# A change to a kernel

A Trainium2 kernel in Tile for eight cores. Each change is traced through the code before it is run; then its result is given, and at the end why.

## The inputs

From the reference program:

~~~python
D_MODEL = 1024
BATCH = 1
SEQ = 1024
DEPTH = 1
EPS = 1e-6
DN_HEADS = 8
DN_DK = 128
DN_DV = 128
DN_QK_WIDTH = DN_HEADS * DN_DK
DN_WIDTH = DN_HEADS * DN_DV
CONV_K = 4
CHUNK = 64
DIL_CONFIGS = ((128, 1), (512, 4), (2048, 16))
HEADS_PER_GROUP = 4
ATTN_HEADS = HEADS_PER_GROUP * len(DIL_CONFIGS)
ATTN_HEAD_DIM = 64
ATTN_WIDTH = ATTN_HEADS * ATTN_HEAD_DIM
ATTN_BLOCK = 128
IN_SPLITS = (DN_QK_WIDTH, DN_QK_WIDTH, DN_WIDTH, DN_WIDTH, DN_HEADS, DN_HEADS,
             ATTN_WIDTH, ATTN_WIDTH, ATTN_WIDTH, ATTN_WIDTH, D_MODEL, D_MODEL)
N_IN = sum(IN_SPLITS)
kernel_name = "hybrid_gated_deltanet_dilated_attn_block"
_drawn_inputs = setup_float32
def setup_float32(seed: int = 0) -> dict:
    key = jax.random.key(0)
    ks = jax.random.split(key, 16)
    f32 = jnp.float32
    d = D_MODEL
    x = jax.random.normal(ks[0], (BATCH, SEQ, d), f32)
    c = jax.random.normal(ks[1], (BATCH, d), f32)
    norm_w = 1.0 + 0.02 * jax.random.normal(ks[2], (DEPTH, d), f32)
    ada_w = jax.random.normal(ks[3], (DEPTH, d, 3 * d), f32) * d ** -0.5
    ada_b = 0.01 * jax.random.normal(ks[4], (DEPTH, 3 * d), f32)
    w_in = jax.random.normal(ks[5], (DEPTH, d, N_IN), f32) * d ** -0.5
    conv_w = jax.random.normal(ks[6], (DEPTH, CONV_K, 2 * DN_QK_WIDTH + DN_WIDTH), f32) * CONV_K ** -0.5
    a_log = jnp.log(jax.random.uniform(ks[7], (DEPTH, DN_HEADS), f32, 1.0, 16.0))
    dt = jnp.exp(jax.random.uniform(ks[8], (DEPTH, DN_HEADS), f32, np.log(1e-3), np.log(1e-1)))
    dt_bias = dt + jnp.log(-jnp.expm1(-dt))
    dn_norm_w = 1.0 + 0.02 * jax.random.normal(ks[9], (DEPTH, DN_DV), f32)
    w_proj_a = jax.random.normal(ks[10], (DEPTH, DN_WIDTH, d), f32) * DN_WIDTH ** -0.5
    w_proj_b = jax.random.normal(ks[11], (DEPTH, ATTN_WIDTH, d), f32) * ATTN_WIDTH ** -0.5
    w_out = jax.random.normal(ks[12], (DEPTH, d, d), f32) * d ** -0.5
    final_norm_w = 1.0 + 0.02 * jax.random.normal(ks[13], (d,), f32)
    return {"x": x, "c": c, "norm_w": norm_w, "ada_w": ada_w, "ada_b": ada_b, "w_in": w_in,
            "conv_w": conv_w, "a_log": a_log, "dt_bias": dt_bias, "dn_norm_w": dn_norm_w,
            "w_proj_a": w_proj_a, "w_proj_b": w_proj_b, "w_out": w_out, "final_norm_w": final_norm_w}
def setup_float32(seed=0):
    import zlib
    import numpy as np
    out = dict(_drawn_inputs(seed))
    spreads = {}
    factors = {'norm_w': 6.119, 'ada_b': 7.57, 'dn_norm_w': 22.413, 'final_norm_w': 7.445}
    for name, (base, spread) in spreads.items():
        noise = np.random.default_rng([zlib.crc32(name.encode()), seed]).standard_normal(out[name].shape)
        drawn = base * np.exp(spread * noise) if base else spread * noise
        out[name] = __import__('jax').numpy.asarray(drawn.astype(out[name].dtype))
    for name, factor in factors.items():
        out[name] = (out[name] * factor).astype(out[name].dtype)
    return out
def setup_inputs():
    return {k: jnp.asarray(v).astype(jnp.bfloat16) for k, v in setup_float32(0).items()}
~~~

## The kernel

This version passes the check below.

~~~python
import numpy as np
import ml_dtypes
from concourse import mybir, bass
from concourse.libnrt import PhysicalAddress
from concourse.replica_groups import get_dma_mask_from_physical, logical_to_physical_core_id
bf = mybir.dt.bfloat16
f32 = mybir.dt.float32
AF = mybir.ActivationFunctionType
OP = mybir.AluOpType
X = mybir.AxisListType.X
CORES = ("core_a", "core_b", "hbm")
GROUPS = [list(range(8))]
NEG = -1.0e30
def input_shard_spec():
    return {"ada_w": (None, None, CORES), "ada_b": (None, CORES)}
def _constants():
    s = np.arange(128)[:, None]
    i = np.arange(128)[None, :]
    eye = (s == i)
    le = (s <= i)
    gt = (s > i)
    def sib(m):
        return (s // m == i // m) & (s % m < m // 2) & (i % m >= m // 2)
    blocks = [eye, le, gt, -1.0 * gt, s // 2 == i // 2, np.ones((128, 128))] + [sib(m) for m in (16, 32, 64, 128)]
    blocks += [(sib(m).T)[:, np.arange(128) % m < m // 2] for m in (4, 8)]
    cst = np.concatenate([b.astype(np.float32) for b in blocks], axis=1)
    same = (s % 4) == (i % 4)
    low = i <= s
    up = i >= s
    am = [np.where(m, 0.0, NEG) for m in (up, low, same, same & low)]
    cst = np.concatenate([cst] + am, axis=1).astype(ml_dtypes.bfloat16)
    perm = [(s == 64 * h + i // 2) & (i % 2 == r) for h in range(2) for r in range(2)]
    perm += [(s // 2 == i % 64) & (i // 64 == h) & (s % 2 == r) for r in range(2) for h in range(2)]
    cst = np.concatenate([cst] + perm, axis=1).astype(ml_dtypes.bfloat16)
    x = np.arange(384)[None, :]
    per = []
    for p in range(2):
        d = 2 * s + p + 128 - x
        per.append(np.where((d >= 0) & (d <= 128), 0.0, NEG))
    per = np.concatenate(per, axis=0).astype(ml_dtypes.bfloat16)
    sel = np.concatenate([s < 64, s >= 64], axis=0).astype(np.float32)
    return cst, per, sel
def to_rank0(arm):
    r = arm.logical % 8
    base = arm.logical - r
    dst = logical_to_physical_core_id(base, 0)
    masks = [get_dma_mask_from_physical(logical_to_physical_core_id(base + q, 0), dst) for q in range(8)]
    return r, PhysicalAddress.from_phys(dst), masks
def kernel(tc, ins, outs):
    nc = tc.nc
    out = outs[0]
    V, A, G, T = nc.vector, nc.scalar, nc.gpsimd, nc.tensor
    pid = nc.partition_id()
    cst_np, per_np, sel_np = _constants()
    cst_d = nc.inline_tensor(cst_np, name="cst_tab")
    per_d = nc.inline_tensor(per_np, name="per_tab")
    sel_d = nc.inline_tensor(sel_np, name="sel_tab")
    par = pid % 2
    jh = pid // 2
    w_in = ins["w_in"]
    from contextlib import ExitStack
    with ExitStack() as es:
        P = es.enter_context(tc.sbuf_pool(name="sb", bufs=1))
        PSD = es.enter_context(tc.psum_pool(name="psd", bufs=3))
        PSF = es.enter_context(tc.psum_pool(name="psf", bufs=2))
        PA = es.enter_context(tc.psum_pool(name="pa", bufs=3))
        share = {"rhsb": "ada", "Mn": "wdn1", "MT": "raw1", "MoT5": "dgx", "AT": "ksq", "Qe": "Yf0", "Sst": "wdn1",
                 "osq": "raw1", "ozw": "MoT2", "rst": "MoT3", "yT": "dgx", "glI": "wdn0", "qd": "wdn2", "aT": "raw0", "qsq": "raw2",
                 "t1": "wdn2", "pxs": "Yf3", "mgT": "wdn0", "xf": "UW", "ybn": "dcw", "xown": "wdn3", "z2": "Yf2"}
        def sb(shape, dt, name):
            return P.tile(shape, dt, name=name, tag=share.get(name, name))
        def psd(shape=(128, 512), dt=f32):
            return PSD.tile(list(shape), dt, name="pd", tag="pd")
        def psf(shape=(128, 512), dt=f32):
            return PSF.tile(list(shape), dt, name="pf", tag="pf")
        def pa(shape=(128, 512), dt=f32):
            return PA.tile(list(shape), dt, name="pa_", tag="pa_")
        def dma(out_, in_):
            nc.sync.dma_start(out=out_, in_=in_)
        A.preload_act_table(AF.Silu)
        crow = sb([8, 128], bf, "crow")
        dma(crow[:], ins["c"][0, :].rearrange("(k p) -> k p", p=128))
        idt = sb([128, 128], bf, "idt")
        dma(idt[:], cst_d[:, 0:128])
        ada = sb([128, 8, 384], bf, "ada")
        sm = sb([11, 128], bf, "sm")
        smc = sb([13, 128], bf, "smc")
        xx = [sb([128, 4, 1024], bf, f"xx{i}") for i in range(2)]
        def xt(r):
            return xx[r // 4][:, r % 4, :]
        def xload(*rs):
            for r in rs:
                dma(xt(r), ins["x"][0, r * 128:(r + 1) * 128, :])
        xload(0, 1, 2)
        dma(sm[0:3, :], ins["ada_b"][0, :].rearrange("(k p) -> k p", p=128))
        for q in range(2):
            dma(ada[:, 4 * q:4 * q + 4, :], ins["ada_w"][0, 512 * q:512 * q + 512, :].rearrange("(k p) n -> p k n", p=128))
        dma(sm[3:11, :], ins["norm_w"][0, :].rearrange("(k p) -> k p", p=128))
        xload(3)
        for n, o in enumerate((0, 1024, 2048)):
            dma(smc[4 * n:4 + 4 * n, :], ins["conv_w"][0, :, bass.ds(pid * 128 + o, 128)])
        dma(smc[12:13, :], ins["dn_norm_w"][0:1, :])
        xload(4, 5)
        pt = psd((128, 8), bf)
        T.transpose(pt[:], crow[:], idt[0:8, 0:8])
        sc = sb([128, 8], bf, "sc")
        start = ExitStack()
        start.enter_context(tc.manual_schedule(engines={mybir.EngineType.Activation, mybir.EngineType.DVE}))
        silu_c = A.activation(sc[:], pt[:], AF.Silu)
        A.preload_act_table_set("natural_log_exp_and_others")
        eps = sb([128, 2], f32, "eps")
        V.memset(eps[:, 0:1], 1e-6)
        V.memset(eps[:, 1:2], 4 * 0.016384e-6)
        ssx = sb([128, 8], f32, "ssx")
        rsx = sb([128, 8], f32, "rsx")
        def stat(r, eng):
            jk = P.tile([128, 1024], bf, name="jk", tag="pT", bufs=3)
            if eng is A:
                A.activation(jk[:], xt(r), AF.Square, accum_out=ssx[:, r:r + 1])
            else:
                V.scalar_tensor_tensor(jk[:], in0=xt(r), scalar=1.0, in1=xt(r), op0=OP.mult, op1=OP.mult, accum_out=ssx[:, r:r + 1])
        stat(0, A)
        stat(1, V)
        stat(2, A)
        pt = psd((128, 11), bf)
        T.transpose(pt[:], sm[:], idt[0:11, 0:11])
        tm = sb([128, 11], f32, "tm")
        V.tensor_copy(tm[:], pt[:])
        nw = tm[:, 3:11]
        pm = psd()
        for k in range(8):
            for b in range(3):
                lastM = T.matmul(pm[:, 4 * k + b:4 * k + b + 1], lhsT=ada[:, k, b * 128:(b + 1) * 128], rhs=sc[:, k:k + 1], start=True, stop=True)
        warm = pa()
        with tc.issue_after(lastM.ins):
            for _ in range(25):
                T.matmul(warm[:, 0:128], lhsT=idt[:], rhs=idt[:], start=True, stop=True)
        mmine = sb([128, 3], f32, "mmine")
        V.tensor_reduce(mmine[:], pm[:, 0:32].rearrange("p (k b) -> p b k", b=4)[:, 0:3, :], op=OP.add, axis=X)
        V.tensor_tensor(mmine[:], mmine[:], tm[:, 0:3], op=OP.add)
        mod = sb([128, 8, 3], f32, "mod")
        with tc.collective(replica_groups=GROUPS, shared_outs=[mod[:]], sems=1) as cc:
            inc = cc.remote_dma_broadcast_einops(mod[:], mmine[:], remote_sem=cc.sems[0], repeat="R p f -> S p R f")
            cc.wait_inc(cc.sems[0], inc, acquire=[mod[:]])
        V.tensor_copy(xx[1][:, 2:4, 0:3], mmine[:].unsqueeze(1).to_broadcast([128, 2, 3]))
        xload(6, 7)
        wdn = [sb([128, 8, 128], bf, f"wdn{i}") for i in range(4)]
        def wslice(tl, off):
            dma(tl, w_in[0, :, bass.ds(off, tl.shape[-1])].rearrange("(k p) n -> p k n", p=128))
        wslice(wdn[1][:], pid * 128 + 1024)
        wba = sb([128, 8, 2], bf, "wba")
        wslice(wba[:, :, 0:1], pid + 4096)
        wslice(wba[:, :, 1:2], pid + 4104)
        wat = sb([128, 8, 6, 128], bf, "wat")
        QO, KO, VO, ZO = 4112, 4880, 5648, 6416
        order = [(QO, 1), (QO, 2), (QO, 0), (ZO, 0), (ZO, 1), (ZO, 2), (KO, 1), (KO, 2), (VO, 1), (VO, 2), (KO, 0), (VO, 0)]
        jodd = jh % 2
        swap = {2: ZO - QO, 3: QO - ZO, 10: VO - KO, 11: KO - VO}
        def wat_load(n):
            o, g = order[n]
            off = jh * 64 + (o + g * 256)
            if n in swap:
                off = off + jodd * swap[n]
            wslice(wat[:, :, n // 2, (n % 2) * 64:(n % 2) * 64 + 64], off)
        wat_load(10)
        wat_load(11)
        alog = sb([128, 2], bf, "alog")
        dma(alog[:, 0:1], ins["a_log"][0, bass.ds(pid, 1)].partition_broadcast(128))
        dma(alog[:, 1:2], ins["dt_bias"][0, bass.ds(pid, 1)].partition_broadcast(128))
        cst = sb([128, 23 * 128], bf, "cst")
        dma(cst[:], cst_d[:, :])
        def C(n):
            return cst[:, n * 128:(n + 1) * 128]
        ident, tri_le, gt, ngt, bd2, ones = idt[:], C(1), C(2), C(3), C(4), C(5)
        sibm = [None, None, C(6), C(7), C(8), C(9)]
        half = [cst[:, 1280:1344], cst[:, 1344:1408]]
        am12 = cst[:, 11 * 128:15 * 128]
        perm = cst[:, 15 * 128:23 * 128].rearrange("p (k x y n) -> p k x y n", k=2, x=2, y=2)
        wslice(wdn[2][:], pid * 128 + 2048)
        for n in (0, 1, 6, 7, 2, 3):
            wat_load(n)
        pmask = sb([128, 384], bf, "pmask")
        dma(pmask[:], per_d[bass.ds(par * 128, 128), :])
        q0sel = sb([128, 1], f32, "q0sel")
        dma(q0sel[:], sel_d[bass.ds(jodd * 128, 128), :])
        for n in (8, 9, 4, 5):
            wat_load(n)
        wslice(wdn[3][:], pid * 128 + 3072)
        wslice(wdn[0][:], pid * 128)
        wgg = sb([128, 2, 8, 128], bf, "wgg")
        wslice(wgg[:, 0], pid * 128 + 7184)
        wslice(wgg[:, 1], pid * 128 + 8208)
        wpa = sb([128, 8, 1024], bf, "wpa")
        wbA = sb([128, 4, 1024], bf, "wbA")
        wbB = sb([128, 2, 1024], bf, "wbB")
        wpb = ins["w_proj_b"]
        for q in range(4):
            dma(wpa[:, 2 * q:2 * q + 2, :], ins["w_proj_a"][0, 256 * q:256 * q + 256, :].rearrange("(k p) n -> p k n", p=128))
        dma(wbA[0:64, :, :], wpb[0, 256:512, :].rearrange("(j d) n -> d j n", d=64))
        dma(wbA[64:128, :, :], wpb[0, 512:768, :].rearrange("(j d) n -> d j n", d=64))
        wpb0 = wpb[0, 0:256, :].rearrange("(j o d) n -> d o j n", o=2, d=64)
        dma(wbB[64:128, :, :], wpb0[:, 0])
        dma(wbB[0:64, :, :], wpb0[:, 1])
        pba, pk, pg = pa(), pa(), pa()
        raw = [sb([128, 1027], bf, f"raw{n}") for n in range(3)]
        for n in range(3):
            G.memset(raw[n][:, 0:3], 0.0)
        def rawp(n, ps, h):
            pt = ps()
            for k in range(8):
                T.matmul(pt[:], lhsT=wdn[n][:, k, :], rhs=hT[:, k, 512 * h:512 * h + 512], start=(k == 0), stop=(k == 7))
            A.copy(raw[n][:, 3 + 512 * h:3 + 512 * h + 512], pt[:])
        def kraw(pt, h, ks):
            for k in ks:
                T.matmul(pt[:], lhsT=wdn[1][:, k, :], rhs=hT[:, k, 512 * h:512 * h + 512], start=(k == 0), stop=(k == 7))
        def pba_row(r):
            for k in range(8):
                T.matmul(pba[:, 2 * r:2 * r + 2], lhsT=hT[:, k, r * 128:(r + 1) * 128], rhs=wba[:, k, :], start=(k == 0), stop=(k == 7))
        def keep_warm(n):
            for _ in range(n):
                T.matmul(pg[:, 128:256], lhsT=idt[:], rhs=idt[:], start=True, stop=True)
        hT = sb([128, 8, 1024], bf, "hT")
        dgx = sb([128, 8, 128], bf, "dgx")
        modf = mod[:].rearrange("p a b -> p (a b)")
        s1 = sb([128, 8], f32, "s1")
        shiftc = modf[:, 0:8]
        def rstd(r):
            sl = slice(r, r + 4)
            A.activation(rsx[:, sl], ssx[:, sl], AF.Ln, scale=1.0 / 1024, bias=eps[:, 0:1])
            A.activation(rsx[:, sl], rsx[:, sl], AF.Exp, scale=-0.5)
        def diag(r):
            for u in range(r, r + 4):
                d_ = V.tensor_scalar(dgx[:, u, :], ident, rsx[:, u:u + 1], None, op0=OP.mult)
            return d_
        def turn(h, k):
            pt = psf() if k in (3, 4) or (h, k) == (1, 7) else psd()
            for q in range(4):
                r = 4 * h + q
                T.matmul(pt[:, q * 128:(q + 1) * 128], lhsT=xt(r)[:, k * 128:(k + 1) * 128], rhs=dgx[:, r, :], start=True, stop=True)
            if h == 0:
                keep_warm(3)
            if k % 2 == 0:
                return A.activation(hT[:, k, 512 * h:512 * h + 512], pt[:], AF.Identity, scale=s1[:, k:k + 1], bias=shiftc[:, k:k + 1])
            else:
                return V.tensor_scalar(hT[:, k, 512 * h:512 * h + 512], pt[:], s1[:, k:k + 1], shiftc[:, k:k + 1], op0=OP.mult, op1=OP.add)
        stat(3, A)
        stat(4, V)
        rstd(0)
        diag(0)
        V.scalar_tensor_tensor(s1[:], in0=modf[:, 8:16], scalar=1.0, in1=nw, op0=OP.add, op1=OP.mult)
        stat(5, A)
        start2 = ExitStack()
        start2.enter_context(tc.manual_schedule(engines={mybir.EngineType.PE}))
        turn(0, 0)
        turn(0, 1)
        turn(0, 2)
        turn(0, 3)
        stat(6, A)
        stat(7, V)
        pt = psf((128, 13), bf)
        T.transpose(pt[:], smc[:], idt[0:13, 0:13])
        tmc = sb([128, 13], f32, "tmc")
        V.tensor_copy(tmc[:], pt[:])
        turn(0, 4)
        turn(0, 5)
        rstd(4)
        diag(4)
        turn(0, 6)
        turn(0, 7)
        for k in range(5):
            turn(1, k)
        pba_row(0)
        pba_row(1)
        pt0 = psd()
        lastV = turn(1, 5)
        kraw(pt0, 0, range(4))
        lastA = turn(1, 6)
        kraw(pt0, 0, range(4, 8))
        lastV = turn(1, 7)
        A.copy(raw[1][:, 3:515], pt0[:])
        for r in range(2, 8):
            pba_row(r)
        pt1 = psd()
        kraw(pt1, 1, range(8))
        start2.close()
        start.close()
        A.copy(raw[1][:, 515:1027], pt1[:])
        dnw = tmc[:, 12:13]
        dcw = sb([128, 2, 4, 128], bf, "dcw")
        for n in (1, 2):
            for j in range(4):
                G.tensor_tensor(dcw[:, n - 1, j, :], ident, tmc[:, 4 * n + j:4 * n + j + 1].to_broadcast([128, 128]), op=OP.mult)
        act = sb([128, 3, 1024], bf, "act")
        ba = sb([128, 8, 2], f32, "ba")
        V.tensor_copy(ba[:].rearrange("p a b -> p (a b)"), pba[:, 0:16])
        ea = sb([128, 1], f32, "ea")
        dtb = sb([128, 1], f32, "dtb")
        with tc.issue_after(lastV.ins), tc.issue_after(lastA.ins):
            A.activation(ea[:], alog[:, 0:1], AF.Exp)
            V.tensor_scalar(ea[:], ea[:], -1.0, None, op0=OP.mult)
            V.tensor_copy(dtb[:], alog[:, 1:2])
        y = sb([128, 8], f32, "y")
        ay = sb([128, 8], f32, "ay")
        V.tensor_scalar(y[:], ba[:, :, 1], dtb[:], None, op0=OP.add)
        V.scalar_tensor_tensor(ay[:], in0=y[:], scalar=-1.0, in1=y[:], op0=OP.mult, op1=OP.max)
        A.activation(ay[:], ay[:], AF.Exp, scale=-1.0)
        ln1 = A.activation(ay[:], ay[:], AF.Ln, bias=1.0)
        V.scalar_tensor_tensor(y[:], in0=y[:], scalar=0.0, in1=ay[:], op0=OP.max, op1=OP.add)
        V.tensor_scalar(y[:], y[:], ea[:], None, op0=OP.mult)
        gh = sb([128, 2, 8], bf, "gh")
        V.tensor_copy(gh[:, 0, :], y[:])
        V.tensor_tensor(gh[:, 1, :], y[:], gh[:, 0, :], op=OP.subtract)
        beta = sb([128, 8], f32, "beta")
        A.activation(beta[:], ba[:, :, 0], AF.Exp, scale=-1.0)
        V.tensor_scalar(beta[:], beta[:], 1.0, None, op0=OP.add)
        V.reciprocal(beta[:], beta[:])
        es3 = ExitStack()
        es3.enter_context(tc.issue_after(ln1.ins))
        def bc_in(ap):
            return ap.unsqueeze(1).to_broadcast([128, 8, 128])
        def bc_col(ap):
            return ap.unsqueeze(2).to_broadcast([128, 8, 128])
        def c8(t):
            return t[:].rearrange("p (c i) -> p c i", c=8)
        def hs(t, h):
            return t[:, 4 * h:4 * h + 4, :]
        def f2(t):
            return t.rearrange("p a b -> p (a b)")
        def t8(name):
            return sb([128, 8, 128], bf, name)
        def gated(out_, pt, p0=0, p1=128):
            th = P.tile([128, 512], f32, name="th", tag="th", bufs=2)
            t = A.activation(th[p0:p1, :], pt[p0:p1, :], AF.Tanh, scale=0.5)
            V.scalar_tensor_tensor(out_, in0=th[p0:p1, :], scalar=1.0, in1=pt[p0:p1, :], op0=OP.add, op1=OP.mult)
            return t
        def proj(n, ps):
            res_ = []
            for h in range(2):
                if n != 1:
                    rawp(n, ps, h)
                pt = ps()
                for j in range(4):
                    T.matmul(pt[:], lhsT=dcw[:, n - 1, j, :], rhs=raw[n][:, 512 * h + j:512 * h + j + 512], start=(j == 0), stop=(j == 3))
                res_.append(gated(act[:, n, 512 * h:512 * h + 512], pt))
            return res_
        tanhs = proj(1, psd)
        kv0 = sb([128, 1024], bf, "kv0")
        pt = psf()
        for k in range(8):
            T.matmul(pt[:], lhsT=wat[:, k, 5, :], rhs=hT[:, k, bass.ds(par * 512, 512)], start=(k == 0), stop=(k == 7))
        kvh = sb([128, 512], bf, "kvh")
        A.copy(kvh[:], pt[:])
        kva = sb([128, 8, 512], bf, "kva")
        with tc.collective(replica_groups=GROUPS, shared_outs=[kva[:]], sems=1) as cc:
            inc = cc.remote_dma_broadcast_einops(kva[:], kvh[:], remote_sem=cc.sems[0], repeat="R p f -> S p R f")
            cc.wait_inc(cc.sems[0], inc, acquire=[kva[:]])
        qT, kT, vT = act[:, 0, :], act[:, 1, :], act[:, 2, :]
        xa = P.tile([128, 4, 8, 128], bf, name="dk0", tag="xx0")
        xb = P.tile([128, 4, 8, 128], bf, name="dk1", tag="xx1")
        Ag, Xi, Em, ET = xa[:, 0], xa[:, 1], xa[:, 2], xa[:, 3]
        GB, glI, XT, MnI = xb[:, 0], xb[:, 1], xb[:, 2], xb[:, 3]
        V.tensor_tensor(Ag, bc_in(tri_le), bc_col(gh[:, 0, :]), op=OP.mult)
        for n, m in enumerate((tri_le, gt, ones)):
            for i in range(2):
                T.matmul(pg[:, n * 8:n * 8 + 8], lhsT=m, rhs=gh[:, i, :], start=(i == 0), stop=(i == 1))
        eg = sb([128, 3, 8], f32, "eg")
        A.activation(eg[:].rearrange("p a b -> p (a b)"), pg[:, 0:24], AF.Exp)
        for h in range(2):
            pt = psd()
            for q in range(4):
                T.matmul(pt[:, q * 128:(q + 1) * 128], lhsT=Ag[:, 4 * h + q, :], rhs=gt, start=True, stop=True)
            A.activation(f2(hs(Em, h)), pt[:], AF.Exp)
            V.tensor_tensor(hs(Em, h), hs(Em, h), ngt.unsqueeze(1).to_broadcast([128, 4, 128]), op=OP.mult)
        ksq = sb([128, 1024], bf, "ksq")
        for h in range(2):
            V.tensor_tensor(ksq[:, 512 * h:512 * h + 512], kT[:, 512 * h:512 * h + 512], kT[:, 512 * h:512 * h + 512], op=OP.mult)
        for c in range(8):
            T.matmul(pk[:, c:c + 1], lhsT=ksq[:, c * 128:(c + 1) * 128], rhs=ones[:, 0:1], start=True, stop=True)
        kn = sb([128, 8], f32, "kn")
        rk = sb([128, 8], f32, "rk")
        rk2 = sb([128, 8], f32, "rk2")
        nt = sb([128, 8], f32, "nt")
        i32 = mybir.dt.int32
        V.tensor_scalar(kn[:], pk[:, 0:8], 4e-6, None, op0=OP.add)
        V.reciprocal(rk2[:], kn[:])
        brk2 = sb([128, 8], f32, "brk2")
        bG = sb([128, 8], f32, "bG")
        rbv = sb([128, 8], f32, "rbv")
        V.tensor_tensor(brk2[:], beta[:], rk2[:], op=OP.mult)
        def mm8(dst_fn, groups):
            for h in range(2):
                pt = psd()
                for q in range(4):
                    c = 4 * h + q
                    for n, (l, r) in enumerate(groups):
                        T.matmul(pt[:, q * 128:(q + 1) * 128], lhsT=l[:, c, :], rhs=r[:, c, :], start=(n == 0), stop=(n == len(groups) - 1))
                dst_fn(h, pt[:].rearrange("p (a b) -> p a b", a=4))
        knT8 = kT.rearrange("p (c i) -> p c i", c=8)
        qT8 = qT.rearrange("p (c i) -> p c i", c=8)
        Yf = []
        for l in range(6):
            Yf.append(t8(f"Yf{l}"))
            G.memset(f2(Yf[l][:]).bitcast(mybir.dt.uint32), 0)
        Mn = t8("Mn")
        def scaled(h, p_):
            for q in range(4):
                c = 4 * h + q
                V.scalar_tensor_tensor(Mn[:, c, :], in0=p_[:, q, :], scalar=brk2[:, c:c + 1], in1=Em[:, c, :], op0=OP.mult, op1=OP.mult)
        mm8(scaled, [(knT8, knT8)])
        for h in range(2):
            V.tensor_tensor(hs(MnI, h), hs(Mn, h), ident.unsqueeze(1).to_broadcast([128, 4, 128]), op=OP.add)
        pt = psd((128, 1024), bf)
        for c in range(8):
            T.transpose(pt[:, c * 128:(c + 1) * 128], MnI[:, c, :], ident)
        V.tensor_tensor(Xi, MnI, bc_in(bd2), op=OP.mult)
        MT = t8("MT")
        for h in range(2):
            A.copy(hs(MT, h), hs(c8(pt), h))
        V.tensor_tensor(XT, c8(pt), bc_in(bd2), op=OP.mult)
        MoT = [MT, MT]
        for l in range(2, 6):
            m = t8(f"MoT{l}")
            G.tensor_tensor(m[:], MT[:], bc_in(sibm[l]), op=OP.mult)
            MoT.append(m)
        def lo(t, m):
            return t.rearrange("p c (b h) -> p c b h", h=m)[:, :, :, 0:m // 2]
        def hi(t, m):
            return t.rearrange("p c (b h) -> p c b h", h=m)[:, :, :, m // 2:m]
        for l in range(6):
            m = 4 << l
            def mmh(lt, rt):
                pt = psd()
                for c in range(8):
                    T.matmul(pt[:, c * 64:(c + 1) * 64].rearrange("p (b h) -> p b h", h=m // 2), lhsT=lt[:, c, :], rhs=rt[:, c], start=True, stop=True)
                return pt[:].rearrange("p (c b h) -> p c b h", c=8, h=m // 2)
            Y = lo(Yf[l][:], m)
            p_ = mmh(MoT[l], lo(Xi, m))
            if l < 2:
                V.tensor_tensor(Y, p_, half[l].rearrange("p (b h) -> p b h", h=m // 2).unsqueeze(1).to_broadcast([128, 8, 128 // m, m // 2]), op=OP.mult)
            else:
                A.copy(Y, p_)
            pu = mmh(XT, Y) if l < 5 else None
            pv = mmh(Yf[l], hi(XT, m))
            if l < 5:
                V.tensor_tensor(lo(Xi, m), pu, lo(Xi, m), op=OP.add)
            V.tensor_tensor(hi(XT, m), pv, hi(XT, m), op=OP.add)
        V.tensor_tensor(bG[:], brk2[:], eg[:, 0, :], op=OP.mult)
        def newton(r, v, t, steps):
            V.tensor_scalar(r.bitcast(i32), v.bitcast(i32), -0.5, 1597463007.0, op0=OP.mult, op1=OP.add)
            for _ in range(steps):
                V.scalar_tensor_tensor(t, in0=r, scalar=-0.5, in1=r, op0=OP.mult, op1=OP.mult)
                V.tensor_tensor(t, t, v, op=OP.mult)
                V.scalar_tensor_tensor(r, in0=t, scalar=1.5, in1=r, op0=OP.add, op1=OP.mult)
        newton(rk[:], kn[:], nt[:], 3)
        V.scalar_tensor_tensor(rbv[:], in0=beta[:], scalar=0.5, in1=rk[:], op0=OP.mult, op1=OP.mult)
        G.tensor_tensor(glI, bc_in(ident), bc_col(eg[:, 2, :]), op=OP.mult)
        tanhs += proj(2, psf)
        hTp = hT[:].rearrange("p k (u two) -> p k u two", two=2)
        q1z = sb([128, 512], bf, "q1z")
        q2z = sb([128, 512], bf, "q2z")
        q0z = sb([128, 512], bf, "q0z")
        G.memset(q1z[64:128, :], 0.0)
        G.memset(q2z[0:64, :], 0.0)
        zsB = sb([128, 512], bf, "zsB")
        zsA = sb([128, 512], bf, "zsA")
        k12 = sb([128, 512], bf, "k12")
        v12 = sb([128, 512], bf, "v12")
        def aproj(n):
            pt = psf()
            for k in range(8):
                T.matmul(pt[:], lhsT=wat[:, k, n, :], rhs=hTp[:, k, :, bass.ds(par, 1)].rearrange("p u o -> p (u o)"), start=(k == 0), stop=(k == 7))
            return pt
        pt = aproj(0)
        V.tensor_copy(q1z[0:64, :], pt[0:64, :])
        A.copy(q2z[64:128, :], pt[64:128, :])
        pt = aproj(3)
        A.copy(k12[:], pt[:])
        V.tensor_copy(kv0[:].rearrange("p (a b) -> p a b", a=2), kva[:, bass.ds(jh * 2, 2), :])
        pt = aproj(1)
        A.activation(q0z[:], pt[:], AF.Copy, scale=q0sel[:])
        tanhs.append(gated(zsB[:], pt))
        qc = P.tile([128, 2, 1024], f32, name="qc", tag="kva")
        for h in range(2):
            rawp(0, psf, h)
        for j in range(4):
            G.tensor_tensor(qc[:, min(j, 1), :], raw[0][:, j:j + 1024], tmc[:, j:j + 1].to_broadcast([128, 1024]), op=OP.mult)
            if j:
                G.tensor_tensor(qc[:, 0, :], qc[:, 0, :], qc[:, 1, :], op=OP.add)
        rhsb = sb([128, 8, 256], bf, "rhsb")
        kdec = sb([128, 8, 128], bf, "kdec")
        pt = pa((128, 1024), bf)
        for c in range(8):
            T.transpose(pt[:, c * 128:(c + 1) * 128], kT[:, c * 128:(c + 1) * 128], ident)
        for h in range(2):
            hc = slice(4 * h, 4 * h + 4)
            V.tensor_tensor(rhsb[:, hc, 128:256], hs(c8(pt), h), bG[:, hc].unsqueeze(2).to_broadcast([128, 4, 128]), op=OP.mult)
        for c in range(8):
            A.activation(kdec[:, c, :], pt[:, c * 128:(c + 1) * 128], AF.Copy, scale=eg[:, 1, c:c + 1])
        pt = pa((128, 1024), bf)
        for c in range(8):
            T.transpose(pt[:, c * 128:(c + 1) * 128], vT[:, c * 128:(c + 1) * 128], ident)
        V.tensor_tensor(rhsb[:, 0:4, 0:128], hs(c8(pt), 0), rbv[:, 0:4].unsqueeze(2).to_broadcast([128, 4, 128]), op=OP.mult)
        for c in range(4, 8):
            A.activation(rhsb[:, c, 0:128], pt[:, c * 128:(c + 1) * 128], AF.Copy, scale=rbv[:, c:c + 1])
        UW = sb([128, 8, 256], bf, "UW")
        for c in range(0, 8, 2):
            pt = psd()
            for q in range(2):
                T.matmul(pt[:, q * 256:(q + 1) * 256], lhsT=XT[:, c + q, :], rhs=rhsb[:, c + q, :], start=True, stop=True)
            e = A.copy if (c // 2) % 2 else V.tensor_copy
            e(UW[:, c:c + 2, :], pt[:].rearrange("p (a b) -> p a b", a=2))
        U, W = UW[:, :, 0:128], UW[:, :, 128:256]
        AT = t8("AT")
        mm8(lambda h, p_: V.tensor_tensor(hs(AT, h), hs(glI, h), p_, op=OP.subtract), [(W, kdec)])
        Sst = t8("Sst")
        V.memset(Sst[:, 0, :], 0.0)
        for c in range(7):
            pt = psd()
            T.matmul(pt[:, 0:128], lhsT=kdec[:, c, :], rhs=U[:, c, :], start=True, stop=(c == 0))
            if c:
                T.matmul(pt[:, 0:128], lhsT=AT[:, c, :], rhs=Sst[:, c, :], start=False, stop=True)
            V.tensor_copy(Sst[:, c + 1, :], pt[:, 0:128])
        vk = sb([128, 12, 128], bf, "vk")
        k12p = k12[:].rearrange("p (b i r) -> p b i r", b=2, r=2)
        ybo = sb([128, 8, 2, 64], bf, "ybo")
        ybu = ybo[:].rearrange("p s g (i r) -> p g s i r", r=2)
        zAu = zsA[:].rearrange("p (s i r) -> p s i r", s=8, r=2)
        pe = sb([128, 2944], bf, "pe")
        md = sb([128, 8, 2], f32, "md")
        units = []
        off = 0
        for blk in range(4):
            w = 256 if blk == 0 else 384
            k0 = 256 * blk + 256 - w
            segs = [(0, w, q0z[:, blk * 128:blk * 128 + 128], kv0[:, k0:k0 + w], pmask[:, 384 - w:384])]
            units.append((off, w, segs))
            off += w
        for b in range(2):
            for rho in range(2):
                q1, q2 = [t[:].rearrange("p (b i r) -> p b i r", b=2, r=2)[:, b, :, rho] for t in (q1z, q2z)]
                ks = [k12p[:, n, :, rho] for n in range(2)]
                if b == 0:
                    segs = [(0, 128, q1, ks[0], am12[:, 128:256]), (128, 128, q2, ks[0], am12[:, 384:512])]
                else:
                    segs = [(n * 128, 128, (q1, q1, q2, q2)[n], ks[n % 2], am12[:, n * 128:n * 128 + 128]) for n in range(4)]
                units.append((off, 128 * len(segs), segs))
                off += 128 * len(segs)
        for n in (4, 5, 6, 7, 0, 1, 2, 3):
            off, w, segs = units[n]
            sp_ = pa()
            for (o, sw, q_, r_, m_) in segs:
                T.matmul(sp_[:, o:o + sw], lhsT=ident, rhs=m_, start=True, stop=False)
                T.matmul(sp_[:, o:o + sw], lhsT=q_, rhs=r_, start=False, stop=True)
            V.reduce_max(md[:, n, 0:1], sp_[:, 0:w], axis=X)
            V.tensor_scalar(md[:, n, 0:1], md[:, n, 0:1], -0.125, None, op0=OP.mult)
            A.activation(pe[:, off:off + w], sp_[:, 0:w], AF.Exp, scale=0.125, bias=md[:, n, 0:1], accum_out=md[:, n, 1:2])
        pt = aproj(4)
        A.copy(v12[:], pt[:])
        pt = aproj(2)
        tanhs.append(gated(zsA[:], pt))
        z2 = sb([128, 8, 128], bf, "z2")
        for h in range(2):
            pt = psf()
            for k in range(8):
                T.matmul(pt[:], lhsT=wdn[3][:, k, :], rhs=hT[:, k, 512 * h:512 * h + 512], start=(k == 0), stop=(k == 7))
            tanhs.append(gated(f2(hs(z2, h)), pt))
        dnw2 = sb([128, 1], f32, "dnw2")
        V.tensor_scalar(dnw2[:], dnw, 0.5 * float(np.sqrt(128.0)), None, op0=OP.mult)
        v12p = v12[:].rearrange("p (b i r) -> p b i r", b=2, r=2)
        pt = pa((128, 1024), bf)
        for rho in range(2):
            for b in range(2):
                n = rho * 2 + b
                T.transpose(pt[:, n * 128:(n + 1) * 128], v12p[:, b, :, rho], ident)
        V.tensor_copy(vk[:, 0:4, :], pt[:, 0:512].rearrange("p (a b) -> p a b", a=4))
        pt = pa((128, 1024), bf)
        for n in range(8):
            T.transpose(pt[:, n * 128:(n + 1) * 128], kv0[:, n * 128:(n + 1) * 128], ident)
        vk_last = V.tensor_copy(vk[:, 4:12, :], c8(pt))
        hl = sb([128, 2, 2, 2, 2, 2], bf, "hl")
        oth = sb([128, 2, 8], f32, "oth")
        md5 = md[:].rearrange("p (k u) c -> p k (u c)", k=2)
        hl3 = hl[:].rearrange("p k h b x c -> p k h (b x c)")
        V.tensor_copy(hl3[:, :, 0, :], md5)
        V.tensor_tensor(hl3[:, :, 1, :], md5, hl3[:, :, 0, :], op=OP.subtract)
        pc_ = pa()
        pc = pc_[:, 0:32].rearrange("p (k h b x c) -> p k h b x c", k=2, h=2, b=2, x=2)
        for kind in range(2):
            for x in range(2):
                for y_ in range(2):
                    T.matmul(pc[:, kind, :, :, x, :], lhsT=perm[:, kind, x, y_, :], rhs=hl[:, 1 - kind, :, :, y_, :], start=(y_ == 0), stop=(y_ == 1))
        pch = pc_[:, 0:32].rearrange("p (k h n) -> p k h n", k=2, h=2)
        V.tensor_copy(oth[:], pch[:, :, 0, :])
        V.tensor_tensor(oth[:], oth[:], pch[:, :, 1, :], op=OP.add)
        mo = md[:].rearrange("p u c -> p c u")
        ot = oth[:].rearrange("p k (u c) -> p c (k u)", c=2)
        wx = sb([128, 4, 8], f32, "wx")
        V.tensor_tensor(wx[:, 2, :], mo[:, 0, :], ot[:, 0, :], op=OP.min)
        V.tensor_tensor(wx[:, 0, :], wx[:, 2, :], mo[:, 0, :], op=OP.subtract)
        V.tensor_tensor(wx[:, 1, :], wx[:, 2, :], ot[:, 0, :], op=OP.subtract)
        A.activation(wx[:, 0:2, :], wx[:, 0:2, :], AF.Exp)
        V.tensor_tensor(wx[:, 2, :], wx[:, 0, :], mo[:, 1, :], op=OP.mult)
        V.tensor_tensor(wx[:, 3, :], wx[:, 1, :], ot[:, 1, :], op=OP.mult)
        V.tensor_tensor(wx[:, 2, :], wx[:, 2, :], wx[:, 3, :], op=OP.add)
        V.reciprocal(wx[:, 2, :], wx[:, 2, :])
        V.tensor_tensor(wx[:, 3, :], wx[:, 0, :], wx[:, 2, :], op=OP.mult)
        with tc.issue_after(vk_last.ins):
            for h in range(2):
                tanhs.append(gated(act[:, 0, 512 * h:512 * h + 512], qc[:, 0, 512 * h:512 * h + 512]))
        for h in range(2):
            pt = psd()
            T.matmul(pt[:], lhsT=gt, rhs=f2(hs(Ag, h)), start=True, stop=True)
            A.activation(f2(hs(ET, h)), pt[:], AF.Exp)
            pt = psd()
            T.matmul(pt[:], lhsT=ones, rhs=f2(hs(Ag, h)), start=True, stop=True)
            A.activation(f2(hs(GB, h)), pt[:], AF.Exp)
        V.tensor_tensor(ET, ET, bc_in(tri_le), op=OP.mult)
        aT = t8("aT")
        mm8(lambda h, p_: V.tensor_tensor(hs(aT, h), p_, hs(ET, h), op=OP.mult), [(knT8, qT8)])
        qd = t8("qd")
        V.tensor_tensor(qd[:], qT8, GB, op=OP.mult)
        qsq = t8("qsq")
        A.activation(f2(qsq[:]), qT, AF.Square, scale=0.128)
        Qe = t8("Qe")
        mm8(lambda h, p_: V.tensor_tensor(hs(Qe, h), hs(qd, h), p_, op=OP.subtract), [(W, aT)])
        on = sb([128, 8], f32, "on")
        orr = sb([128, 8], f32, "orr")
        ont = sb([128, 8], f32, "ont")
        osq, ozw, rst, yT = t8("osq"), t8("ozw"), t8("rst"), t8("yT")
        for h in range(2):
            pt = psd()
            for q in range(4):
                c = 4 * h + q
                T.matmul(pt[:, q * 128:(q + 1) * 128], lhsT=U[:, c, :], rhs=aT[:, c, :], start=True, stop=(c == 0))
                if c:
                    T.matmul(pt[:, q * 128:(q + 1) * 128], lhsT=Sst[:, c, :], rhs=Qe[:, c, :], start=False, stop=True)
            p3 = pt[:].rearrange("p (a b) -> p a b", a=4)
            A.activation(hs(osq, h), p3, AF.Square)
            V.scalar_tensor_tensor(hs(ozw, h), in0=p3, scalar=dnw2[:], in1=hs(z2, h), op0=OP.mult, op1=OP.mult)
        pt = psd()
        for c in range(8):
            T.matmul(pt[:, c:c + 1], lhsT=qsq[:, c, :], rhs=ones[:, 0:1], start=True, stop=False)
            T.matmul(pt[:, c:c + 1], lhsT=osq[:, c, :], rhs=ones[:, 0:1], start=False, stop=True)
        V.tensor_scalar(on[:], pt[:, 0:8], 4 * 0.016384e-6, None, op0=OP.add)
        newton(orr[:], on[:], ont[:], 2)
        for h in range(2):
            V.tensor_tensor(hs(rst, h), ident.unsqueeze(1).to_broadcast([128, 4, 128]), orr[:, 4 * h:4 * h + 4].unsqueeze(2).to_broadcast([128, 4, 128]), op=OP.mult)
            pt = psd()
            T.matmul(pt[:], lhsT=ones, rhs=f2(hs(rst, h)), start=True, stop=True)
            V.tensor_tensor(hs(yT, h), pt[:].rearrange("p (a b) -> p a b", a=4), hs(ozw, h), op=OP.mult)
        for n, (off, w, segs) in enumerate(units):
            dz = P.tile([128, 128], bf, name="dz", tag="dz", bufs=4)
            G.tensor_tensor(dz[:], ident, wx[:, 3, n:n + 1].to_broadcast([128, 128]), op=OP.mult)
            pT = P.tile([128, 4, 128], bf, name="pT", tag="pT", bufs=3)
            nblk = w // 128
            pt = pa()
            for q in range(nblk):
                T.matmul(pt[:, q * 128:(q + 1) * 128], lhsT=pe[:, off + q * 128:off + (q + 1) * 128], rhs=dz[:], start=True, stop=True)
            e = A.copy if n % 2 else V.tensor_copy
            e(pT[:, 0:nblk, :], pt[:, 0:nblk * 128].rearrange("p (a b) -> p a b", a=nblk))
            po = pa() if nblk == 4 else pt[:, 512 - 128 * (1 if n < 4 else 2):512]
            if n < 4:
                for q in range(nblk):
                    T.matmul(po[:, 0:128], lhsT=vk[:, 4 + 2 * n + 2 - nblk + q, :], rhs=pT[:, q, :], start=(q == 0), stop=(q == nblk - 1))
                V.scalar_tensor_tensor(ybo[:, 2 * n:2 * n + 2, 1, :], in0=po[:, 0:128].rearrange("p (s i) -> p s i", s=2), scalar=0.5, in1=zsB[:, n * 128:n * 128 + 128].rearrange("p (s i) -> p s i", s=2), op0=OP.mult, op1=OP.mult)
                continue
            b, rho = (n - 4) // 2, n % 2
            for g in range(2):
                for q in range(nblk // 2):
                    T.matmul(po[:, g * 128:(g + 1) * 128], lhsT=vk[:, rho * 2 + q, :], rhs=pT[:, g * (nblk // 2) + q, :], start=(q == 0), stop=(q == nblk // 2 - 1))
                ps_ = slice(64 * g, 64 * g + 64)
                V.scalar_tensor_tensor(ybu[ps_, 0, 4 * b:4 * b + 4, :, rho], in0=po[ps_, g * 128:(g + 1) * 128].rearrange("p (s i) -> p s i", s=4), scalar=0.5, in1=zAu[ps_, 4 * b:4 * b + 4, :, rho], op0=OP.mult, op1=OP.mult)
        ybr = sb([128, 8, 128], bf, "ybr")
        with tc.collective(replica_groups=GROUPS, shared_outs=[ybr[:]], sems=1) as cc:
            inc = cc.remote_dma_broadcast_einops(ybr[:], ybo[:].rearrange("p s g i -> p s (g i)"), remote_sem=cc.sems[0], rearrange="R P S F -> S P R F")
            cc.wait_inc(cc.sems[0], inc, acquire=[ybr[:]])
        sga = [None, None]
        for g in (1, 0):
            sgm = P.tile([128, 8, 128], bf, name=f"sgm{g}", tag=f"sgm{g}")
            for h in range(2):
                pt = psf()
                for k in range(8):
                    T.matmul(pt[:], lhsT=wgg[:, g, k, :], rhs=hT[:, k, 512 * h:512 * h + 512], start=(k == 0), stop=(k == 7))
                tanhs.append(A.activation(f2(hs(sgm, h)), pt[:], AF.Tanh, scale=0.5))
            sga[g] = P.tile([128, 8, 128], bf, name=f"sga{g}", tag=f"sga{g}")
            with tc.collective(replica_groups=GROUPS, shared_outs=[sga[g][:]], sems=1) as cc:
                inc = cc.remote_dma_broadcast_einops(sga[g][:], sgm[:], remote_sem=cc.sems[0], rearrange="R P S F -> S P R F")
                cc.wait_inc(cc.sems[0], inc, acquire=[sga[g][:]])
        yall = t8("yall")
        with tc.collective(replica_groups=GROUPS, shared_outs=[yall[:]], sems=1) as cc:
            inc = cc.remote_dma_broadcast_einops(yall[:], yT[:], remote_sem=cc.sems[0], rearrange="R P S F -> S P R F")
            cc.wait_inc(cc.sems[0], inc, acquire=[yall[:]])
        es3.close()
        woa = P.tile([128, 6, 1024], bf, name="woa", tag="wat")
        wob = sb([128, 2, 1024], bf, "wob")
        for q in range(3):
            dma(woa[:, 2 * q:2 * q + 2, :], ins["w_out"][0, 256 * q:256 * q + 256, :].rearrange("(k p) n -> p k n", p=128))
        dma(wob[:], ins["w_out"][0, 768:1024, :].rearrange("(k p) n -> p k n", p=128))
        def wo(k):
            return woa[:, k, :] if k < 6 else wob[:, k - 6, :]
        xown = sb([128, 1024], bf, "xown")
        dma(xown[:], ins["x"][0, bass.ds(pid * 128, 128), :])
        fnw = sb([128, 1024], bf, "fnw")
        dma(fnw[:], ins["final_norm_w"][:].partition_broadcast(128))
        ybr4 = ybr[:].rearrange("p (j two) (g i) -> p j two g i", two=2, g=2)
        t1, t2, mgT = t8("t1"), t8("t2"), t8("mgT")
        ybn = sb([128, 2, 64, 2], bf, "ybn")
        for j in range(4):
            hp = slice(0, 64) if j % 2 else slice(64, 128)
            A.copy(ybn[hp, j // 2], ybr4[hp, j, :, 1, :].rearrange("p two i -> p i two"))
        def yb(j):
            return ybr4[:, j, :, 0, :].rearrange("p two i -> p i two") if j < 4 else ybn[:, j - 4]
        def wb(j, n):
            return (wbA[:, j] if j < 4 else wbB[:, j - 4])[:, n * 128:n * 128 + 128]
        for h in range(2):
            pt = psd()
            for q in range(4):
                n = 4 * h + q
                for j in range(6):
                    T.matmul(pt[:, q * 128:(q + 1) * 128].rearrange("p (i r) -> p i r", r=2), lhsT=wb(j, n), rhs=yb(j), start=(j == 0), stop=(j == 5))
            V.scalar_tensor_tensor(hs(t2, h), in0=sga[1][:, 4 * h:4 * h + 4, :], scalar=1.0, in1=pt[:].rearrange("p (a b) -> p a b", a=4), op0=OP.add, op1=OP.mult)
        tail = ExitStack()
        pre = ExitStack()
        for i_ in tanhs:
            pre.enter_context(tc.issue_after(i_.ins))
        A.preload_act_table_set("natural_log_exp_and_others")
        pre.close()
        tail.enter_context(tc.manual_schedule(engines={mybir.EngineType.Activation, mybir.EngineType.DVE}))
        for h in range(2):
            pt = psf()
            for q in range(4):
                n = 4 * h + q
                for k in range(8):
                    T.matmul(pt[:, q * 128:(q + 1) * 128], lhsT=wpa[:, k, n * 128:n * 128 + 128], rhs=yall[:, k, :], start=(k == 0), stop=(k == 7))
            V.scalar_tensor_tensor(hs(t1, h), in0=sga[0][:, 4 * h:4 * h + 4, :], scalar=1.0, in1=pt[:].rearrange("p (a b) -> p a b", a=4), op0=OP.add, op1=OP.mult)
            V.tensor_tensor(hs(mgT, h), hs(t1, h), hs(t2, h), op=OP.add)
        px = [[pa() for _ in range(2)]]
        px.append([pa(), psf()])
        def half64(t, u):
            return t[:, :, 64 * u:64 * u + 64]
        def blocks64(pt):
            return pt[:].rearrange("p (a b) -> p a b", a=8)
        for u in range(2):
            for h in range(2):
                T.matmul(px[u][h][64 * u:64 * u + 64, :], lhsT=ident[:, 64 * u:64 * u + 64], rhs=xown[:, 512 * h:512 * h + 512], start=True, stop=False)
        pxs = t8("pxs")
        hgate = sb([128, 8], f32, "hgate")
        V.tensor_scalar(hgate[:], modf[:, 16:24], 0.5, None, op0=OP.mult)
        def pxt(u, pt, ns):
            for n in ns:
                for k in range(8):
                    T.matmul(pt[:, n * 64:n * 64 + 64], lhsT=wo(k)[:, n * 128:n * 128 + 128], rhs=half64(mgT, u)[:, k, :], start=(k == 0), stop=(k == 7))
        def pxt_out(u, pt):
            V.tensor_tensor(half64(pxs, u), blocks64(pt), hgate[:].unsqueeze(2).to_broadcast([128, 8, 64]), op=OP.mult)
        pxt0, pxt1 = psd(), psd()
        pxt(0, pxt0, range(8))
        pxt_out(0, pxt0)
        pxt(1, pxt1, range(4))
        xf = sb([128, 1024], f32, "xf")
        ss = sb([128, 4], f32, "ss")
        res = [[P.tile([128, 512], bf, name=f"res{u}{h}", tag=f"res{u}{h}") for h in range(2)] for u in range(2)]
        ev = [P.tile([128, 8, 512], bf, name=f"ev{i}", tag=f"xx{i}") for i in range(2)]
        for i in range(2):
            for r in range(8):
                G.memset(ev[i][:, r, :].bitcast(mybir.dt.uint32), 0)
        for u in range(2):
            rows = slice(64 * u, 64 * u + 64)
            for n in range(8):
                T.matmul(px[u][n // 4][rows, (n % 4) * 128:(n % 4) * 128 + 128], lhsT=half64(pxs, u)[:, n, :], rhs=ident, start=False, stop=(n % 4 == 3))
            jk2 = P.tile([128, 1024], bf, name="jk2", tag="th", bufs=2)
            for h in range(2):
                sl = slice(512 * h, 512 * h + 512)
                A.activation(jk2[rows, sl], px[u][h][rows, :], AF.Square, accum_out=ss[rows, 2 * h:2 * h + 1])
                V.tensor_tensor(xf[rows, sl], px[u][h][rows, :], fnw[rows, sl], op=OP.mult)
                if h == 0:
                    V.tensor_scalar(ss[rows, 1:2], ss[rows, 0:1], 1.0 / 1024, 1e-6, op0=OP.mult, op1=OP.add)
            if u == 0:
                pxt(1, pxt1, range(4, 8))
                pxt_out(1, pxt1)
            A.activation(ss[rows, 2:3], ss[rows, 2:3], AF.Ln, scale=1.0 / 1024, bias=ss[rows, 1:2])
            A.activation(ss[rows, 2:3], ss[rows, 2:3], AF.Exp, scale=-0.5)
            V.tensor_scalar(res[u][0][rows, :], xf[rows, 0:512], ss[rows, 2:3], None, op0=OP.mult)
            A.activation(res[u][1][rows, :], xf[rows, 512:1024], AF.Copy, scale=ss[rows, 2:3])
        tail.close()
        pieces = [(u, h, slice(64 * u, 64 * u + 64)) for u in range(2) for h in range(2)]
        with tc.collective(replica_groups=GROUPS, shared_outs=[ev[0][:], ev[1][:]], sems=4) as cc:
            for arm in tc.SwitchCoreId(engines=[mybir.EngineType.Pool], n=128):
                r, d, masks = to_rank0(arm)
                if r == 0:
                    cc.wait_entry_barrier(synchronizes=[ev[0][:], ev[1][:]])
                for i, (u, h, rows) in enumerate(pieces):
                    if r:
                        cc.remote_dma(ev[h][rows, r, :], res[u][h][rows, :], remote_sem=cc.sems[i], pid=d.pnc, routing_id=d.rid, dma_engine_mask=masks[r])
            for i, (u, h, rows) in enumerate(pieces):
                for arm in tc.SwitchCoreId(engines=[mybir.EngineType.Pool], n=128):
                    r, d, masks = to_rank0(arm)
                    if r == 0:
                        cc.wait_inc(cc.sems[i], sum(bin(m).count("1") for m in masks[1:]), acquire=[ev[h][rows, :, :]])
        own = out[0, 0:1024, :].rearrange("(r p) n -> p r n", p=128)
        with tc.manual_schedule(engines={mybir.EngineType.SP}):
            for u in range(2):
                for u_, h, rows in pieces[2 * u:2 * u + 2]:
                    dma(out[0, rows, 512 * h:512 * h + 512], res[u][h][rows, :])
                for u_, h, rows in pieces[2 * u:2 * u + 2]:
                    dma(own[rows, 1:8, 512 * h:512 * h + 512], ev[h][rows, 1:8, :])
~~~

## The check

Each version is built for the chip and then run in the instruction-level simulator with its race detector on. The run must end, and the outputs must be finite and agree with the reference within bounds. A version can fail by a data race, a semaphore race, a deadlock, NaN or inf, wrong values, a read of memory that it has not written, or a refusal by the build. The simulator fills memory that was never written with NaN and refuses most reads of bytes that still belong to an earlier tile. Tile gives a tile its slot at its first write; tiles of one tag take their slots in the order in which the code first writes them, while other ready work may be reordered; a deadlock over slots is found when the kernel is built.

## Change 1, to the kernel above

~~~diff
--- before.py
+++ after.py
@@ -670,10 +670,6 @@
                     T.matmul(po[:, g * 128:(g + 1) * 128], lhsT=vk[:, rho * 2 + q, :], rhs=pT[:, g * (nblk // 2) + q, :], start=(q == 0), stop=(q == nblk // 2 - 1))
                 ps_ = slice(64 * g, 64 * g + 64)
                 V.scalar_tensor_tensor(ybu[ps_, 0, 4 * b:4 * b + 4, :, rho], in0=po[ps_, g * 128:(g + 1) * 128].rearrange("p (s i) -> p s i", s=4), scalar=0.5, in1=zAu[ps_, 4 * b:4 * b + 4, :, rho], op0=OP.mult, op1=OP.mult)
-        ybr = sb([128, 8, 128], bf, "ybr")
-        with tc.collective(replica_groups=GROUPS, shared_outs=[ybr[:]], sems=1) as cc:
-            inc = cc.remote_dma_broadcast_einops(ybr[:], ybo[:].rearrange("p s g i -> p s (g i)"), remote_sem=cc.sems[0], rearrange="R P S F -> S P R F")
-            cc.wait_inc(cc.sems[0], inc, acquire=[ybr[:]])
         sga = [None, None]
         for g in (1, 0):
             sgm = P.tile([128, 8, 128], bf, name=f"sgm{g}", tag=f"sgm{g}")
@@ -690,6 +686,10 @@
         with tc.collective(replica_groups=GROUPS, shared_outs=[yall[:]], sems=1) as cc:
             inc = cc.remote_dma_broadcast_einops(yall[:], yT[:], remote_sem=cc.sems[0], rearrange="R P S F -> S P R F")
             cc.wait_inc(cc.sems[0], inc, acquire=[yall[:]])
+        ybr = sb([128, 8, 128], bf, "ybr")
+        with tc.collective(replica_groups=GROUPS, shared_outs=[ybr[:]], sems=1) as cc:
+            inc = cc.remote_dma_broadcast_einops(ybr[:], ybo[:].rearrange("p s g i -> p s (g i)"), remote_sem=cc.sems[0], rearrange="R P S F -> S P R F")
+            cc.wait_inc(cc.sems[0], inc, acquire=[ybr[:]])
         es3.close()
         woa = P.tile([128, 6, 1024], bf, name="woa", tag="wat")
         wob = sb([128, 2, 1024], bf, "wob")
@@ -712,6 +712,20 @@
             return ybr4[:, j, :, 0, :].rearrange("p two i -> p i two") if j < 4 else ybn[:, j - 4]
         def wb(j, n):
             return (wbA[:, j] if j < 4 else wbB[:, j - 4])[:, n * 128:n * 128 + 128]
+        pre = ExitStack()
+        tail = ExitStack()
+        for i_ in tanhs:
+            pre.enter_context(tc.issue_after(i_.ins))
+        A.preload_act_table_set("natural_log_exp_and_others")
+        pre.close()
+        tail.enter_context(tc.manual_schedule(engines={mybir.EngineType.Activation, mybir.EngineType.DVE}))
+        for h in range(2):
+            pt = psf()
+            for q in range(4):
+                n = 4 * h + q
+                for k in range(8):
+                    T.matmul(pt[:, q * 128:(q + 1) * 128], lhsT=wpa[:, k, n * 128:n * 128 + 128], rhs=yall[:, k, :], start=(k == 0), stop=(k == 7))
+            V.scalar_tensor_tensor(hs(t1, h), in0=sga[0][:, 4 * h:4 * h + 4, :], scalar=1.0, in1=pt[:].rearrange("p (a b) -> p a b", a=4), op0=OP.add, op1=OP.mult)
         for h in range(2):
             pt = psd()
             for q in range(4):
@@ -719,20 +733,6 @@
                 for j in range(6):
                     T.matmul(pt[:, q * 128:(q + 1) * 128].rearrange("p (i r) -> p i r", r=2), lhsT=wb(j, n), rhs=yb(j), start=(j == 0), stop=(j == 5))
             V.scalar_tensor_tensor(hs(t2, h), in0=sga[1][:, 4 * h:4 * h + 4, :], scalar=1.0, in1=pt[:].rearrange("p (a b) -> p a b", a=4), op0=OP.add, op1=OP.mult)
-        tail = ExitStack()
-        pre = ExitStack()
-        for i_ in tanhs:
-            pre.enter_context(tc.issue_after(i_.ins))
-        A.preload_act_table_set("natural_log_exp_and_others")
-        pre.close()
-        tail.enter_context(tc.manual_schedule(engines={mybir.EngineType.Activation, mybir.EngineType.DVE}))
-        for h in range(2):
-            pt = psf()
-            for q in range(4):
-                n = 4 * h + q
-                for k in range(8):
-                    T.matmul(pt[:, q * 128:(q + 1) * 128], lhsT=wpa[:, k, n * 128:n * 128 + 128], rhs=yall[:, k, :], start=(k == 0), stop=(k == 7))
-            V.scalar_tensor_tensor(hs(t1, h), in0=sga[0][:, 4 * h:4 * h + 4, :], scalar=1.0, in1=pt[:].rearrange("p (a b) -> p a b", a=4), op0=OP.add, op1=OP.mult)
             V.tensor_tensor(hs(mgT, h), hs(t1, h), hs(t2, h), op=OP.add)
         px = [[pa() for _ in range(2)]]
         px.append([pa(), psf()])
@@ -760,9 +760,6 @@
         ss = sb([128, 4], f32, "ss")
         res = [[P.tile([128, 512], bf, name=f"res{u}{h}", tag=f"res{u}{h}") for h in range(2)] for u in range(2)]
         ev = [P.tile([128, 8, 512], bf, name=f"ev{i}", tag=f"xx{i}") for i in range(2)]
-        for i in range(2):
-            for r in range(8):
-                G.memset(ev[i][:, r, :].bitcast(mybir.dt.uint32), 0)
         for u in range(2):
             rows = slice(64 * u, 64 * u + 64)
             for n in range(8):
~~~

### Trace

1. Hunks in order.
 - Hunks 1 and 2 move the `ybr` collective (one semaphore, tile `ybr`, source `ybo`) from before the `sgm`/`sga` loop to after the `yall` collective.
 - Hunks 3 and 4 move `pre`/`tail`, the table preload and the `t1` matmuls (psf banks) ahead of the `t2` matmuls (psd banks). `t2` and `mgT` now share one loop.
 - Hunk 5 deletes sixteen `G.memset(ev[i][:, r, :]...)` writes over both `ev` tiles, tags `xx0` and `xx1`.

2. Collective order. Can the later `ybr` starve a core? Every core now runs sga[1], sga[0], yall, ybr in that order. `yall` needs `yT`, built from `ozw`, `rst`, `orr`; none of these reads `ybo`. `ybr` needs `ybo`, which needs the Pool products `dz`. If `dz` sat behind the `yall` wait on Pool, that wait would still end, because `yT` asks nothing of `dz`. No cycle of waits appears. The block stays ahead of `es3.close()`, and each collective has its own `cc.sems[0]`.

3. `ybr` readers. `ybr4 = ybr[:]...`, the `ybn` copies and `yb(j)` all follow the new position in the text, and `acquire=[ybr[:]]` covers the entire tile. The name is bound before use.

4. `t1` before `t2`. In the first loop, h=0 takes psf, eight contractions for each of n=0..3, then writes `hs(t1, 0)`; h=1 does n=4..7. Each 128-column group is opened with `start=(k == 0)` and finished before the next opens, so clearing the bank's bits harms no unfinished sum.
 The second loop writes `hs(t2, 0)`, then `hs(mgT, 0)` from both halves, then the same for h=1. Every `t1` half has been written by then.

5. Manual order. VectorE inside `tail` now runs t1(0), t1(1), t2(0), mgT(0), t2(1), mgT(1), `hgate`. t2(0) waits on PE, which waits on `ybn` and `ybr`. The `ybn` copies are on ScalarE and come before `tail` is entered; they need only the collective and the `dcw` slot. The preload follows `tanhs`, none of which depends on `t2`. Nothing later in the manual order feeds something earlier.

6. Slots. `t1` has tag `wdn2`, `mgT` has `wdn0`, `t2` its own tag. The swap changes no first-write order within one tag. psf still serves two `t1` tiles before `px[1][1]`; psd still serves two `t2` tiles before `pxt0` and `pxt1`.

7. Deleted memsets. Who writes `ev` before its first read? The only remaining writer is `cc.remote_dma(ev[h][rows, r, :], res[u][h][rows, :], ... pid=d.pnc ...)` under `if r:`. In `to_rank0`, `dst = logical_to_physical_core_id(base, 0)`, so every destination is rank 0 of the group.
 - On rank 0, rank 1 delivers `ev[h][rows, 1, :]`, rank 4 index 4, rank 7 index 7. Four pieces cover u=0,1 and h=0,1, so indices 1..7 are complete over all 128 partitions of both tiles. Index 0 stays unwritten, but the read takes `1:8`. Rank 0 is closed by `wait_inc` with `acquire=[ev[h][rows, :, :]]`.
 - On ranks 1 to 7, no remote write arrives. The explicit `cc.wait_entry_barrier` call and `wait_inc` lie under `if r == 0`, and without the `wait_inc` no arrival is acquired there either.

8. Does a nonzero rank read `ev`? The closing DMA is `dma(own[rows, 1:8, 512 * h:512 * h + 512], ev[h][rows, 1:8, :])`, outside any `SwitchCoreId`. Every core issues it. First trip on rank 3: u=0, h=0, rows 0..63, indices 1..7 of `ev[0]`; last trip: rows 64..127 of `ev[1]`. Neither has a writer on that core.

9. What lies in those bytes? `ev[i]` is 8·512·2 = 8192 bytes per partition; `xx{i}` is 4·1024·2 = 8192 and `dk{i}` is 4·8·128·2 = 8192, all tag `xx{i}` with one buffer. The bytes therefore still hold `dk0`/`dk1` (`Ag`, `Em`, `XT`, `MnI`). `shared_outs` names the tiles but puts no data in them on ranks 1 to 7. The removed memsets were the writes that gave every core defined bytes.

10. Weighing. The reordering holds up. The `ev` read on seven cores has no writer, on every schedule, and the bytes belong to an earlier tile, so the simulator should refuse that read before any output comparison. The forecast is an invalid read at the final output DMA; the remaining doubt is whether the collective's declaration alone counts as a write.

Verdict before the run: it reads memory that it has not written, or goes out of bounds (chance of passing: 10 in 100).

### Result

The version read memory that it had not written, or went out of bounds.

~~~text
concourse.bass_interp.WorkerFailure: Worker process crashed during simulation: 2 (exit code 1), 5 (exit code 1), 7 (exit code 1), 8 (exit code 1)
Worker 2 raised RuntimeError: Attempt to read data for sbuf tensor ev0_1756 (id: 165) accessed memory that's potentially conflicting with
- dk0_581 (line 358, id: 63)
(The other workers' errors are in this exception's `raised`, and on stderr.)
~~~

## Trying a fix

Steps 8 and 9 found it: `ev0_1756` is `ev[0]`, `dk0_581` the earlier tile of tag `xx0`; hunk 5 is the fault. A repair can give indices 1 to 7 of both `ev` tiles local writes on every core; the deleted loop does so.

~~~diff
--- before.py
+++ after.py
@@ -761,4 +761,7 @@
         res = [[P.tile([128, 512], bf, name=f"res{u}{h}", tag=f"res{u}{h}") for h in range(2)] for u in range(2)]
         ev = [P.tile([128, 8, 512], bf, name=f"ev{i}", tag=f"xx{i}") for i in range(2)]
+        for i in range(2):
+            for r in range(8):
+                G.memset(ev[i][:, r, :].bitcast(mybir.dt.uint32), 0)
         for u in range(2):
             rows = slice(64 * u, 64 * u + 64)
~~~

The sixteen memsets cover both `ev` tiles on every core after `dk0` and `dk1` are done, and the entry barrier orders them before the sends into rank 0. They add no tile and no space. The remaining risk is a fault that the refusal hid in the reordered `ybr` collective or in the manual order of `t1`, `t2` and `mgT`; steps 2 to 6 hold, so that risk is small. Chance of passing: 92 in 100.

The patched version passed the check.

The run confirms that sixteen local memsets remove the refusal and that the reordering passes with them; the patched version was not run on a chip. The patch cures the fault and gives up the deletion of hunk 5. Index 0 is never read, so `range(1, 8)` would likely do. The forecast's "steps 2 to 6 hold" needs one note: `cc.wait_inc` by default itself holds no engine, so step 2's "the `yall` wait on Pool" is not at that call.

## Why change 1 failed

The deciding rule is the check's own: most reads of bytes that still belong to an earlier tile are refused, the closing DMA's among them. Declaring a tile in `shared_outs` writes nothing on a core where no data arrives, while the closing read of `ev` runs on every core. Before the change, the local memsets took the slot over and gave those bytes a value on each rank.

On a chip (not run) the read is harmless to rank 0, whose indices 1 to 7 are delivered and acquired. The other ranks would store stale rows where the passing kernel stores zeros, which are no result either, so likely only the checker objects.

The trace in hindsight. Steps 7 to 9 decided it, and they hold.

Step 2 is loose in "the `yall` wait on Pool": `cc.wait_inc` by default only declares a count and itself holds no engine. Its finding of no cycle stands, and the patched version, which keeps the reordering, ran to the end.

Recounted and right: sixteen memsets; 8·512·2, 4·1024·2 and 4·8·128·2, each 8192; indices 1 to 7 on rank 0; seven cores with no writer, of which the message lists four failed workers.

The doubt left in step 10, whether the collective's declaration counts as a write, is settled: it does not on a core where nothing arrives. Nothing rested on left-out lines.

To carry over. When a memset of a receive buffer is deleted, list the writers of that buffer on each rank, and check whether a core that receives nothing still runs the read that follows the collective.
